# A change to a kernel

A Trainium2 kernel in Tile. Each change is traced through the code before it is run; then its result is given, and at the end why.

## The inputs

From the reference program:

~~~python
D_MODEL = 1024
BATCH = 1
SEQ = 256
DEPTH = 2
DEC_BATCH = 8
DEC_SEQ = 1
PAST_LEN = 2048
PAGE_SIZE = 128
N_EVEN = (DEPTH + 1) // 2
N_ODD = DEPTH // 2
D_FF = 2816
NORM_EPS = 1e-6
Q_BLOCK = 128
NEG_INF = -1e30
GDN_HEADS = 4
GDN_DK = 128
GDN_DV = 128
GDN_QK = GDN_HEADS * GDN_DK
GDN_VW = GDN_HEADS * GDN_DV
GDN_CONV_DIM = 2 * GDN_QK + GDN_VW
CONV_W = 4
GDN_CHUNK = 64
DIFF_HEADS = 4
DIFF_DQK = 64
DIFF_DV = 2 * DIFF_DQK
DIFF_QK = DIFF_HEADS * 2 * DIFF_DQK
DIFF_VW = DIFF_HEADS * DIFF_DV
DIFF_EPS = 1e-5
EVEN_IN = GDN_CONV_DIM + GDN_VW + 2 * GDN_HEADS + 2 * DIFF_QK + DIFF_VW
EVEN_OUT = GDN_VW + DIFF_VW
MLA_HEADS = 8
MLA_NOPE = 128
MLA_ROPE = 64
MLA_V = 128
Q_LORA = 384
KV_LORA = 256
ROPE_THETA = 10000.0
MLA_IN = Q_LORA + KV_LORA + MLA_ROPE
MLA_OUT = MLA_HEADS * MLA_V
MLA_SCALE = (MLA_NOPE + MLA_ROPE) ** -0.5
kernel_name = 'hybrid_gdn_diff_mla_macaron_step'
~~~

The reference program's inputs, by name, type and shape:

~~~text
x_prompt: float32 [1, 256, 1024]
x_sample: float32 [8, 1, 1024]
state_gdn_conv: float32 [1, 8, 3, 1536]
state_gdn_rec: float32 [1, 8, 4, 128, 128]
cache_diff_k: float32 [1, 160, 128, 8, 64]
cache_diff_v: float32 [1, 160, 128, 4, 128]
cache_mla_ckv: float32 [1, 160, 128, 256]
cache_mla_kpe: float32 [1, 160, 128, 64]
page_table: int32 [8, 16]
ffn_norm: float32 [2, 2, 1024]
mix_norm: float32 [2, 1024]
ffn_w_gate: float32 [2, 2, 1024, 2816]
ffn_w_up: float32 [2, 2, 1024, 2816]
ffn_w_down: float32 [2, 2, 2816, 1024]
even_w_in: float32 [1, 1024, 3592]
gdn_conv_w: float32 [1, 4, 1536]
gdn_a_log: float32 [1, 4]
gdn_dt_bias: float32 [1, 4]
gdn_norm: float32 [1, 128]
diff_lambda: float32 [1, 4, 64]
diff_subln: float32 [1, 128]
even_w_out: float32 [1, 1024, 1024]
mla_w_in: float32 [1, 1024, 704]
mla_q_norm: float32 [1, 384]
mla_w_uq: float32 [1, 384, 1536]
mla_kv_norm: float32 [1, 256]
mla_w_ukv: float32 [1, 256, 2048]
mla_w_out: float32 [1, 1024, 1024]
final_norm: float32 [1024]
~~~

## The kernel

This version passes the check below. Parts that the changes do not touch are left out, as marked.

~~~python
import math
from contextlib import ExitStack
import numpy as np
import concourse.bass as bass
import concourse.tile as tile
from concourse import mybir
from concourse._compat import with_exitstack
F32 = mybir.dt.float32
F32R = mybir.dt.float32r
BF16 = mybir.dt.bfloat16
I32 = mybir.dt.int32
AF = mybir.ActivationFunctionType
OP = mybir.AluOpType
AX = mybir.AxisListType
D = 1024
KD = 8
NP = 256
NS = 8
NT = NP + NS
FF = 2816
MF = FF // 128
NEG = -1e30
EPS = 1e-6
PAST = 2048
LAM_INIT = 0.8 - 0.6 * math.exp(-0.3 * 0)
MLA_SCALE = (128 + 64) ** -0.5
MAGIC = float(0x5F3759DF)
N_RAW = 2
BONUS = 150.0
# ... lines 30 to 36 stand in the diff
    p = np.arange(128)
    j64 = np.arange(64)
    cols, off = [], {}
    def add(name, a):
        a = np.asarray(a, np.float32).reshape(128, -1)
        off[name] = (sum(c.shape[1] for c in cols), a.shape[1])
        cols.append(a)
    same = (p[:, None] // 64) == (p[None, :] // 64)
    add("tri", same & (p[:, None] <= p[None, :]))
    add("bones", same)
    add("par", np.stack([p < 64, p >= 64], 1))
    q = p % 64
    r32 = np.arange(32)
    add("E", q[:, None] == j64[None, :])
    add("MI", q[:, None] <= j64[None, :])
    add("M1T", (q[:, None] // 2 == j64[None, :] // 2) & (q[:, None] % 2 == 0) & (j64[None, :] % 2 == 1))
    for s in (2, 4, 8, 16, 32):
        add(f"M{s}", (q[:, None] // (2 * s) == j64[None, :] // (2 * s)) & ((q[:, None] // s) % 2 == 1)
            & ((j64[None, :] // s) % 2 == 0))
    add("causal", np.concatenate([np.zeros((128, 128)), np.where(p[None, :] <= p[:, None], 0.0, NEG)], 1))
    add("mapsel", np.stack([(np.arange(8)[None, :] == 2 * h + (p[:, None] >= 64)) for h in range(4)], 1))
    add("maskH", np.where(p[None, :] % 8 == p[:, None] % 8, 0.0, NEG))
    add("selH", p[None, :] % 8 == p[:, None] % 8)
    add("selhM", (p[:, None] % 32 < 8) & ((p[:, None] % 32) // 2 == np.arange(4)[None, :]))
    add("odd", np.stack([p % 2 == 0, p % 2 == 1], 1))
    add("oh", np.broadcast_to(np.arange(63)[None, :] == 31, (128, 63)))
    add("h4", p[:, None] % 4 == np.arange(4)[None, :])
    b = np.arange(64)
    add("selfm", np.where((b[None, :] // 8 == b[None, :] % 8) & (p[:, None] < 8), 0.0, NEG))
    shm = np.arange(128)
    add("hmk", np.broadcast_to(shm % 8 == 2 * (shm // 8 % 4) + shm // 64, (128, 128)))
    add("ohb", p[:, None] == r32[None, :] % 8)
    add("rsel", np.stack([(r32 % 8 == 4 * t + p[:, None] // 32) & (r32 // 8 == p[:, None] % 4) for t in range(2)], 1))
    add("ilo", np.stack([p % 32 // 4 == 1, p % 32 // 4 != 1], 1))
    return np.concatenate(cols, 1), off
def _consts1():
    p = np.arange(128)
    cols, off = [], {}
    def add(name, a):
        a = np.asarray(a, np.float32).reshape(128, -1)
        off[name] = (sum(c.shape[1] for c in cols), a.shape[1])
        cols.append(a)
    inv = np.exp(np.float32(-math.log(10000.0)) * np.arange(0, 64, 2, dtype=np.float32) / np.float32(64)).astype(np.float32)
    pos = np.concatenate([np.arange(NP), np.full(NS, PAST)]).astype(np.float32)
    ang = (pos[None, :] * inv[p % 32][:, None]).astype(np.float32)
    sgn = np.where(p % 64 < 32, -1.0, 1.0)[:, None]
    add("cos", np.cos(ang.astype(np.float64)))
    add("sin", np.sin(ang.astype(np.float64)) * sgn)
    add("causal", np.concatenate([np.zeros((128, 128)), np.where(p[None, :] <= p[:, None], 0.0, NEG)], 1))
    add("maskH", np.where(p[None, :] % 8 == p[:, None] % 8, 0.0, NEG))
    add("selH", p[None, :] % 8 == p[:, None] % 8)
    add("selhM", (p[:, None] % 32) == np.arange(8)[None, :])
    b = np.arange(64)
    add("selfm", np.where((b[None, :] // 8 == b[None, :] % 8) & (p[:, None] < 8), 0.0, NEG))
    return np.concatenate(cols, 1), off
C0, OFF0 = _consts0()
C1, OFF1 = _consts1()
NCST = max(C0.shape[1], C1.shape[1])
VOFF = {}
_n = 0
for _name, _w in (("ffn", 32), ("mix", 16), ("fin", 8), ("cw", 48), ("dtb", 4), ("alog", 4), ("gn", 1),
                  ("sub", 1), ("qn", 3), ("kvn", 2), ("pi", 1)):
# ... lines 99 to 105 stand in the diff
B_UKV = N_BLOCKS - 352 - 176 - 64 - 32
RAW = range(B_UKV, B_UKV + 32)
class Op:
    def __init__(self, seq, thread, eng):
        self.seq, self.thread, self.eng = seq, thread, eng
        self.calls, self.acc = [], []
class Thread:
    def __init__(self, gen, prio, flow=False, bonus=0.0):
        self.gen, self.prio, self.flow, self.bonus = gen, prio, flow, bonus
        self.q = {}
        self.time, self.names, self.end, self.over = 0.0, (), 0.0, False
        self.marks = []
    def pending(self):
        return any(self.q.values())
class Virtual:
    def __init__(self, name, slots):
        self.name, self.slots, self.at, self.over = name, slots, None, False
class Slots:
    SHIFT = 20
    def __init__(self, clk, pool, name, n, shape):
        self.clk = clk
        self.real = [pool.tile(shape, F32, tag=f"{name}{i}", name=f"{name}{i}", bufs=1) for i in range(n)]
        self.owner = [None] * n
    def tile(self, keep=False):
        c, p = self.clk, self.real[0]
        v = Virtual(f"v{len(c.virtual)}", self)
        ap = bass.AP(p.tensor, len(c.virtual) << self.SHIFT, p.ap)
        c.virtual.append(v)
        if not keep and c.cur:
            c.segment.append(v)
        return ap
    def idle(self):
        w = self.clk.waiting
        return [i for i, o in enumerate(self.owner) if o is None or (o.over and not w.get(o.name))]
    def since(self, i, eng):
        o, c = self.owner[i], self.clk
        return c.last_use(c.reg.get(o.name, ()), eng) if o else 0.0
    def first(self, eng):
        return min((self.since(i, eng), i) for i in self.idle())
    def bind(self, v, eng):
        v.at = self.first(eng)[1]
        o = self.owner[v.at]
        self.clk.prev[v.name] = o.name if o else None
        self.owner[v.at] = v
class Clock:
    TOL = 60.0
    AHEAD = 12
    MARGIN = 60.0
    def __init__(self):
        self.free, self.reg, self.prev, self.rings = {}, {}, {}, {}
        self.pipe = self.hw = 0.0
        self.columns = {}
        self.spare = None
        self.seq = 0
        self.cur = self.atom = None
        self.waiting = {}
        self.done = {}
        self.virtual, self.segment = [None], []
    def virt(self, ap):
        return self.virtual[ap.offset >> Slots.SHIFT] if self.tracked(ap) else None
    def real(self, x):
        v = self.virt(x)
# ... lines 168 to 185 left out
            def tile(self, shape, dt, tag="", name="", bufs=bufs):
                t = pool.tile(shape, dt, tag=tag or name, name=name or tag, bufs=bufs)
                ring = clk.rings.setdefault((id(pool), tag or name), [])
                clk.prev[t.tensor.name] = ring[-bufs] if len(ring) >= bufs else None
                ring.append(t.tensor.name)
                return t
# ... lines 192 to 467 left out
def hybrid_trunk_kernel(ctx: ExitStack, tc: tile.TileContext, wall, xT, wba, vecs, cst0, cst1, ident_d, convst,
# ... lines 469 to 475 left out
    sb = clk.pool(ctx.enter_context(tc.tile_pool(name="sb", bufs=1)), 1)
    wp = clk.pool(ctx.enter_context(tc.tile_pool(name="wp", bufs=1)), 1)
    tmp = clk.pool(ctx.enter_context(tc.tile_pool(name="tmp", bufs=1)), 1)
    pp = clk.pool(ctx.enter_context(tc.tile_pool(name="pp", bufs=1, space=bass.MemoryType.PSUM)), 1)
    ctx.enter_context(tc.manual_schedule())
    banks = {t: Slots(clk, pp, "ps_" + t, n, [128, 512]) for t, n in (("pa", 2), ("pc", 1), ("pd", 3))}
    po, pe = (pp.tile([128, 512], F32, tag="ps_" + t, name="ps_" + t, bufs=1) for t in ("po", "pe"))
# ... lines 483 to 487 left out
    def small(name, w, bufs=3):
        return sb.tile([128, w], F32, tag="sm_" + name, name=name, bufs=bufs)
# ... lines 490 to 505 left out
                    self.raw[self.u] = wp.tile([128, 2048], F32, tag="raw", name="raw", bufs=N_RAW)
# ... lines 507 to 601 left out
    pt = sb.tile([128, 8 * NS], I32, name="pt")
# ... lines 603 to 611 left out
        return tuple(sb.tile([128, KD, NT], dt, tag=t, name="w" + t) for t in tags)
# ... lines 613 to 630 left out
    def sum_rows(out, tiles, i=0):
        for j, a in enumerate(tiles):
            mm(out, ones[:, 0:32], a, start=j == 0, stop=j == len(tiles) - 1, tile_position=(0, 32 * i))
    def norm_sums(n, c, scale, eps):
# ... lines 635 to 638 left out
        tr = t1(288, True)
        V.transpose(tr[0:m], nss[0:m])
        yield
        y = rsqrt(tr[0:m].rearrange("p (a b) -> p a b", b=32)[:, :, 0], 9, m)
        free(tr)
# ... lines 644 to 680 left out
    def run(*threads):
        loaders = [x.thread for x in ([LK] if LV is LK else [LK, LV])]
        clk.run([t if isinstance(t, tuple) else (t, False, 0.0) for t in threads], [W.thread] + loaders)
    def wait(*names):
        yield names
# ... lines 686 to 780 left out
    def finish_y():
        s = small("dss", 3, 1)
# ... lines 783 to 803 left out
    ptk = sb.tile([128, 2, 8 * NS], I32, name="ptk")
    class Loader:
        def __init__(self, name, width, index, slots):
            self.name, self.width, self.index = name, width, index
            self.tiles, self.slot, self.free = [], [], []
            self.retired, self.lent = set(), set()
            self.thread = Thread(None, 50)
            self.load(slots)
        def add(self, slots):
            service(self.thread, self.load, slots)
        def load(self, slots):
            self.free += slots
            while self.free and len(self.tiles) < len(self.index):
                slot = self.free.pop(0)
                if isinstance(slot, bass.AP):
                    t = slot
                else:
                    pool, tag, shape = slot
                    self.lent.add(tag)
                    t = pool.tile(shape, F32, tag=tag, name=self.name, bufs=1)
                    if len(shape) > 2:
                        t = t.rearrange("p a b -> p (a b)")
                    t = t[:, 0:self.width]
                src, ix = self.index[len(self.tiles)]
                G.indirect_dma_start(out=t, out_offset=None, in_=src, in_offset=bass.IndirectOffsetOnAxis(ap=ix, axis=0))
                self.tiles.append(t)
                self.slot.append(slot)
                done.add((self.name, len(self.tiles) - 1))
        def release(self, *ns):
            slots = [self.slot[n] for n in ns if not isinstance(self.slot[n], bass.AP)]
            self.lent -= {s[1] for s in slots}
            self.add([s for s in slots if s[1] not in self.retired])
            self.settle()
        def settle(self):
            if self.retired and not self.lent & self.retired:
                clk.done[self.name + " retired"] = 0.0
        def retire(self, tags):
            self.retired.update(tags)
            self.free = [s for s in self.free if isinstance(s, bass.AP) or s[1] not in self.retired]
            self.settle()
        def wait(self, *ns):
            yield tuple((self.name, n) for n in ns)
            yield clk.arrival([self.tiles[n] for n in ns])
    def scores(b, w, load, parts, SM, ready, cc, P, pT):
        n = w.shape[1] // len(parts)
        sp = ps("pc", True)
        for i, part in enumerate(parts):
            yield from load.wait(*part)
            for s in range(n):
                with clk.group():
                    for g in range(4):
                        mm(sp[32 * g:32 * g + 32, 0:128], w[:, n * i + s, :], load.tiles[part[g]][:, s * 128:s * 128 + 128],
                           start=i + s == 0, stop=n * i + s == w.shape[1] - 1, tile_position=(0, 32 * g))
            load.release(*part)
        yield from wait(ready)
        mm(sp[:, 128:136], ident, SM[:, b, :], start=True, stop=True)
        m = small("tm", 1)
        V.tensor_reduce(m, sp[:, 0:136], axis=AX.X, op=OP.max)
        yield
        t = sp[:, 256:384]
        T.transpose(t, m.to_broadcast([128, 128]), ident)
        mk = small("mk", 128, 1)
        V.tensor_tensor(mk, t, cc("maskH"), OP.add)
        M = small("tM", 1)
        V.tensor_reduce(M, mk, axis=AX.X, op=OP.max, negate=True)
        sm = small("tsm", 1)
        S.activation(P[:, 0:136], sp[:, 0:136], AF.Exp, bias=M, accum_out=sm)
        V.transpose(pT, P)
        mm(sp[:, 384:385], cc("selH"), sm, start=True, stop=True)
        r = small("tr", 1)
        V.reciprocal(r, sp[:, 384:385])
        free(sp)
        return r
    def weigh(o, pT, load, strips, vs, dv):
        w = dv // 4
        for v, tiles in enumerate(strips):
            per = 4 // len(tiles)
            yield from load.wait(*tiles)
            with clk.group():
                if v == 3:
                    for j in range(4):
                        mm(o[32 * j:32 * j + 8, w * j:w * j + w], pT[0:8, 128:136], vs[0:8, w * j:w * j + w], start=False, stop=False,
                           tile_position=(0, 32 * j))
                for j in range(4):
                    mm(o[32 * j:32 * j + 8, 0:dv], pT[:, 32 * j + 8 * v:32 * j + 8 * v + 8],
                       load.tiles[tiles[j // per]][:, j % per * dv:(j % per + 1) * dv],
                       start=v == 0, stop=v == 3, tile_position=(0, 32 * j))
            load.release(*tiles)
    Q.dma_start(o_convold, convraw)
    state["xw"] = new_xw()
    stc = sb.tile([128, 12, 8], F32, name="stc")
    lamn = sb.tile([128, 1], F32, name="lamn")
    gexp = sb.tile([128, 4], F32, name="gexp")
    S.activation(lamn, ones[:, 0:1], AF.Tanh)
    rs = Rstd(1.0 / D, EPS)
    def boot():
        rs.sums = ps("pd", True)
        for k in range(KD):
            hilo(state["xw"][0][:, k, :], state["xw"][1][:, k, :], x[:, k, :], vc("ffn", k))
            q = t1()
            if k % 2:
                S.activation(q, x[:, k, :], AF.Square)
            else:
                G.tensor_tensor(q, x[:, k, :], x[:, k, :], OP.mult)
            mm(rs.sums[0:32, 0:NT], ones[:, 0:32], q, start=k == 0, stop=k == KD - 1)
            yield 0.0
        rs.set(None)
    def early():
        V.tensor_scalar(pt, pt, 32.0, vc("pi"), op0=OP.mult, op1=OP.add)
        for i in range(2):
            V.tensor_scalar(ptk[:, i, :], pt, 2.0, float(i), op0=OP.mult, op1=OP.add)
        yield
        t, cv = t1(96).rearrange("p (a b) -> p a b", a=12), cvs.rearrange("p (a i b) -> p a i b", a=12, i=3)
        cw = vc("cw", 0, 48).rearrange("p (a i) -> p a i", i=4)
        G.tensor_tensor(stc, cv[:, :, 0, :], cw[:, :, 0:1].to_broadcast([128, 12, 8]), OP.mult)
        for i in (1, 2):
            G.tensor_tensor(t, cv[:, :, i, :], cw[:, :, i:i + 1].to_broadcast([128, 12, 8]), OP.mult)
            G.tensor_tensor(stc, stc, t, OP.add)
        free(cvs)
        yield
        lv = lamv.rearrange("p (i d) -> p i d", i=4)
        t = t1(128).rearrange("p (i d) -> p i d", i=2)
        V.tensor_tensor(t, lv[:, 0::2, :], lv[:, 1::2, :], OP.mult)
        free(lamv)
        s = small("lams", 2)
        V.tensor_reduce(s, t, axis=AX.X, op=OP.add)
        e = small("lame", 2)
        S.activation(e, s, AF.Exp)
        V.scalar_tensor_tensor(lamn, e[:, 1:2], -LAM_INIT, e[:, 0:1], op0=OP.add, op1=OP.subtract)
        S.activation(gexp, vc("alog", 0, 4), AF.Exp)
        yield
    kvp = ExitStack()
    kv0 = clk.pool(kvp.enter_context(tc.tile_pool(name="kv0", bufs=1)), 1)
    index, KT, VT_ = [], {}, {}
    def keys(b):
        KT[b] = [range(len(index) + i, len(index) + i + 4) for i in (0, 4)]
        index.extend((kpool, ptk[:, i, 4 * b + g:4 * b + g + 1]) for i in range(2) for g in range(4))
# ... lines 941 to 951 stand in the diff
        return [t[:, i * 1056:i * 1056 + w] for i in range(t.shape[1] // 1056)]
    def extra(pool, tag, w, dk=KD):
        return halves(pool.tile([128, dk, NT], F32, tag=tag, name=tag), w)
    side = {}
    for i, a in enumerate(extra(sb, "ya", 1024) + extra(sb, "yb", 1024)):
        side[1 + i] = lambda a=a: LK.add([a])
    for i in range(N_KV):
        side[5 + i] = lambda i=i: LK.add([(kv0, f"kv{i}", [128, 1024])])
    run(boot(), urgent(rs.thread()), early(), flow(ffn(0, "mix", 0, rs, side=side)))
    def mixer0():
        with tc.tile_pool(name="m0", bufs=1) as mp_:
            mp = clk.pool(mp_, 1)
            xh, xl = state["xw"]
            rs = Rstd(1.0 / D, EPS, acc=state["acc"])
            def c0(name, i=0, n=None):
                o, w = OFF0[name]
                return cst[:, o + i:o + (i + n if n else w)]
            W.limit = (B_M0 + 224) // PIECE
            dqkv = mp.tile([128, 12, NT], F32, name="dqkv")
            DQ, DK, DV = dqkv[:, 0:4, :], dqkv[:, 4:8, :], dqkv[:, 8:12, :]
            VT = mp.tile([128, 2, 512], F32, name="VT")
            S2 = mp.tile([128, 12, NT], F32, name="S2")
            Q0, K0, V0 = S2[:, 0:4, :], S2[:, 4:8, :], S2[:, 8:12, :]
            MX = mp.tile([128, 512], F32, name="MX")
            CP = mp.tile([128, 12, 11], F32, name="CP")
            def proj():
                first = yield from lead(xh, xl, ("pa", "pa", "pd", "pc"))
                rb = yield from rs.get()
                for name in WIN:
                    if name == "z0":
                        yield from wait("vtok")
                    if first:
                        p = first.pop(0)
                    else:
                        p = ps("pa", True)
                        block(p[:, :NT], xh, xl, range(0, 4), True, False)
                        yield
                        block(p[:, :NT], xh, xl, range(4, 8), False, True)
                    g, h = name[:-1], int(name[-1])
                    if g == "dq":
                        V.scalar_tensor_tensor(DQ[:, h, :], p[:, :NT], 0.125, rb, op0=OP.mult, op1=OP.mult)
                    elif g == "dk":
                        V.tensor_tensor(DK[:, h, :], p[:, :NT], rb, OP.mult)
                    elif g == "dv":
                        V.tensor_tensor(DV[:, h, :], p[:, :NT], rb, OP.mult)
                    elif g == "z":
                        a, t = t1(), t1()
                        V.tensor_tensor(a, p[:, :NT], rb, OP.mult)
                        S.activation(t, a, AF.Tanh, scale=0.5)
                        V.scalar_tensor_tensor(DV[:, h, :], t, 1.0, a, op0=OP.add, op1=OP.mult)
                    else:
                        i = {"gq": 0, "gk": 4, "gv": 8}[g] + h
                        w = vc("cw", 4 * i, 4)
                        r = t1(NT + 3)
                        G.memset(r[:, 0:3], 0.0)
                        V.tensor_tensor(r[:, 3:NT + 3], p[:, :NT], rb, OP.mult)
                        y, t = t1(), t1()
                        S.activation(y, r[:, 3:NT + 3], AF.Copy, scale=w[:, 3:4])
                        S.activation(t[:, 0:NP], r[:, 0:NP], AF.Copy, scale=w[:, 0:1])
                        for j in (1, 2):
                            V.scalar_tensor_tensor(y[:, 0:NP], r[:, j:j + NP], w[:, j:j + 1], y[:, 0:NP],
                                                   op0=OP.mult, op1=OP.add)
# ... lines 1014 to 1064 left out
            egl = mp.tile([128, 2, 8], F32, name="egl")
            SS = mp.tile([128, 4, 128], F32, name="SS")
            def gdn():
                yield from wait("gk3", ("dsc", 0))
                for base, n0 in ((4, "gk"), (0, "gq")):
                    yield from wait(n0 + "3")
# ... lines 1071 to 1074 left out
                yield from wait("ba")
                ba = state["ba"]
                bp = ps("pd")
                for t in range(3):
                    m = 128 if t < 2 else NS
# ... lines 1080 to 1083 left out
                V.tensor_copy(bt[0:NS, 2, :], bp[0:NS, 16:24])
# ... lines 1085 to 1105 left out
                gp = small("gp", 16, 1)
# ... lines 1107 to 1109 left out
                gc = small("gc", 8, 1)
                V.tensor_copy(gc, cp[:, 0:8])
                gd = small("gd", 8, 1)
                V.tensor_tensor(gd, cp[:, 8:16], gc, OP.subtract)
                eg = small("eg", 8, 1)
                S.activation(eg, gc, AF.Exp)
                ekd = small("ekd", 8, 1)
# ... lines 1117 to 1120 left out
                kbc = small("kbc", 8, 1)
                V.tensor_tensor(kbc, bet8, eg, OP.mult)
                vbc = small("vbc", 8, 1)
# ... lines 1124 to 1161 left out
                yield from wait("gv3")
# ... lines 1163 to 1246 left out
            def gdn_s():
                yield from wait("gb", "gv3", "proj")
                wk, vT = (wp.tile([128, 2 * PIECE * 128], F32, tag=f"whl{i}", name=n, bufs=1) for i, n in enumerate(("gsw", "gsv")))
                recs = [a for t in ("xh", "xl") for h in extra(sb, t, 1056) for a in (h[:, 0:512], h[:, 512:1024])]
                for b in range(NS):
                    Q.dma_start(v3(recs[b], 4), rec[b])
                KK, QQ, KH, VV = (wk[:, 256 * i:256 * i + 256] for i in range(4))
                gr = mp.tile([128, 768], F32R, name="gsr")
# ... lines 1255 to 1260 left out
                gb = small("mfs", 64, 1)
# ... lines 1262 to 1267 left out
                egs = small("egs", 32, 1)
# ... lines 1269 to 1272 left out
                rs = small("grs", 4, 1)
                V.tensor_reduce(rs, t.rearrange("p (a c) -> p a c", a=4), axis=AX.X, op=OP.add)
                er = small("ger", 2, 1)
                S.activation(er, rs[:, 0:2], AF.Exp)
                he = small("ghe", 8, 1)
                V.tensor_tensor(he.rearrange("p (t h) -> p t h", t=2), c0("h4")[:, None, :].to_broadcast([128, 2, 4]),
                                er[:, :, None].to_broadcast([128, 2, 4]), OP.mult)
                hn = small("ghn", 8, 1)
# ... lines 1281 to 1286 left out
                kh = small("gkh", 32, 1)
# ... lines 1288 to 1290 left out
                                kh.rearrange("p (h b) -> p b h", h=4), OP.subtract)
                kq = t1(256)
                V.tensor_tensor(kq, KK, QQ, OP.mult)
                p = ps("pd")
                for t in range(2):
                    mm(p[:, t:t + 1], kq[:, 128 * t:128 * t + 128], ones[:, 0:1], start=True, stop=True)
                qk = small("gqk", 2, 1)
                V.tensor_copy(qk, p[:, 0:2])
                p = ps("pd")
                for t in range(2):
                    T.transpose(p[:, 128 * t:128 * t + 128], KH[:, 128 * t:128 * t + 128], ident)
                    T.transpose(p[:, 256 + 128 * t:384 + 128 * t], VV[:, 128 * t:128 * t + 128], ident)
                S.activation(kT, p[:, 0:256], AF.Copy)
                S.activation(vT, p[:, 256:512], AF.Copy)
                yield
                for t in range(2):
                    r4 = recs[4 * t:4 * t + 4]
                    def against(a):
                        p = ps("pd")
                        with clk.group():
                            for j in range(4):
                                c = 128 * t + 32 * j
                                mm(p[32 * j:32 * j + 32, :], a[:, c:c + 32], r4[j], start=True, stop=True, tile_position=(0, 32 * j))
                        return p
                    pk = against(KK)
                    tc_ = slice(128 * t, 128 * t + 128)
                    d, o = t1(128, True), t1(128, True)
                    for h in range(4):
                        V.scalar_tensor_tensor(d, pk[:, 128 * h:128 * h + 128], hn[:, 4 * t + h:4 * t + h + 1], d if h else vT[:, tc_],
                                               op0=OP.mult, op1=OP.add)
                    V.tensor_scalar(d, d, rs[:, 2 + t:3 + t], None, op0=OP.mult)
                    V.tensor_scalar(o, d, qk[:, t:t + 1], None, op0=OP.mult)
                    yield
                    pq = against(QQ)
                    for j in range(4):
                        e = egs.rearrange("p (h b) -> p h b", h=4)[:, :, 4 * t + j]
                        G.tensor_tensor(v3(r4[j], 4), v3(r4[j], 4), e[:, :, None].to_broadcast([128, 4, 128]), OP.mult)
                    for h in range(4):
                        V.scalar_tensor_tensor(o, pq[:, 128 * h:128 * h + 128], he[:, 4 * t + h:4 * t + h + 1], o, op0=OP.mult, op1=OP.add)
                    dh, dl = t1(128), t1(128)
                    S.activation(dh.bitcast(F32R), d, AF.Copy)
                    V.tensor_tensor(dl, d, dh, OP.subtract)
                    V.tensor_scalar(dl, dl, c0("ilo", 0, 1), None, op0=OP.mult)
                    V.scalar_tensor_tensor(dl, dh, c0("ilo", 1, 1), dl, op0=OP.mult, op1=OP.add)
                    V.tensor_tensor(v3(dx, 4), dl[:, None, :].to_broadcast([128, 4, 128]), c0("h4")[:, :, None].to_broadcast([128, 4, 128]), OP.mult)
                    free(d)
                    yield
                    for j in range(4):
                        rr = slice(32 * j, 32 * j + 12)
                        p = ps("pd")
                        mm(p, kT[rr, tc_], dx[rr, :], start=True, stop=True, tile_position=(32 * j, 0))
                        V.tensor_tensor(r4[j], r4[j], p, OP.add)
                        Q.dma_start(o_recs[4 * t + j], v3(r4[j], 4))
                    p = ps("pd")
                    T.transpose(p[:, 0:128], o, ident)
                    V.tensor_copy(Q0[:, :, NP + 4 * t:NP + 4 * t + 4], p[:, 0:128].rearrange("p (j i h) -> p i h j", j=4, h=4)[:, 0])
                    free(o)
                    yield
                done.add("gdns")
                LK.add(extra(sb, "xh", 1024) + extra(sb, "xl", 1024))
            VS = MX[0:8]
            SM = mp.tile([128, 8, 8], F32, name="SM")
# ... lines 1353 to 1359 stand in the diff
                    gr = slice(32 * g, 32 * g + 32)
                    q = QR[gr].rearrange("p s (h b) -> p s h b", h=4)[:, :, :, b:b + 1].to_broadcast([32, 4, 4, 8])
                    V.tensor_tensor(QW[b % 2][gr, :, :, g, :], q, c0("hmk")[gr].rearrange("p (s h m) -> p s h m", s=4, h=4), OP.mult)
            def dpv():
                yield from wait("dq3")
                V.tensor_copy(QSV, DQ[:, :, NP:NT])
                for s in range(4):
                    for g in range(4):
                        (V.tensor_copy if g % 2 else S.copy)(QR[32 * g:32 * g + 32, s, :],
                                                             DQ[32 * s:32 * s + 32, :, NP:NT])
                q_weights(0)
                done.add("qs")
                yield from wait("dk3")
                Q.dma_start(o_k, DK)
                pr = small("prs", 32, 1)
                V.tensor_tensor(pr.rearrange("p (h b) -> p h b", h=4), QSV, DK[:, :, NP:NT], OP.mult)
                yield
                p = ps("pd")
                for h in range(4):
                    mm(p[0:8, 0:8], c0("mapsel", 8 * h, 8), pr[:, 8 * h:8 * h + 8], start=h == 0, stop=h == 3)
                V.tensor_copy(SM, c0("selfm").rearrange("p (b c) -> p b c", b=8))
                V.tensor_tensor(SM[0:8], SM[0:8], p[0:8, None, 0:8].to_broadcast([8, 8, 8]), OP.add)
                done.add("self")
                yield from wait("dv3")
                Q.dma_start(o_v, DV)
                for b in range(2):
                    p = ps("pd")
                    for h in range(4):
                        T.transpose(p[:, h * 128:h * 128 + 128], DV[:, h, b * 128:b * 128 + 128], ident)
                    S.activation(VT[:, b, :], p, AF.Copy)
                    yield
                p = ps("pd")
                for h in range(4):
                    T.transpose(p[0:8, h * 128:h * 128 + 128], DV[:, h, NP:NT], ident)
                V.tensor_copy(VS, p[0:8, :])
                done.add("vtok")
                yield
            def diff_p():
                yield from wait("vtok")
                for h in range(4):
                    at = {}
                    for qb in range(2):
                        nk = 128 * (qb + 1)
                        pm = ps("pd"), ps("pd")
                        for m in range(2):
                            mr = slice(m * 64, m * 64 + 64)
                            mm(pm[m][:, 0:nk], DQ[mr, h, qb * 128:qb * 128 + 128], DK[mr, h, 0:nk], start=True, stop=True)
                        s = mp.tile([128, 512], F32, tag="dps", name="dps", bufs=1)
                        s3 = s[:, 0:2 * nk].rearrange("p (m k) -> p m k", m=2)
                        for m in range(2):
                            V.tensor_tensor(s3[:, m, :], pm[m][:, 0:nk], c0("causal")[:, 256 - nk:256], OP.add)
                        mx = small("dmx", 2)
                        V.tensor_reduce(mx, s3, axis=AX.X, op=OP.max, negate=True)
                        sm = small("dsm", 2)
                        for m in range(2):
                            S.activation(s3[:, m, :], s3[:, m, :], AF.Exp, bias=mx[:, m:m + 1], accum_out=sm[:, m:m + 1])
                        yield
                        V.reciprocal(sm, sm)
                        V.tensor_tensor(sm[:, 1:2], sm[:, 1:2], lamn, OP.mult)
                        V.tensor_scalar(s3[:, 1, :], s3[:, 1, :], sm[:, 1:2], None, op0=OP.mult)
                        V.scalar_tensor_tensor(s3[:, 0, :], s3[:, 0, :], sm[:, 0:1], s3[:, 1, :], op0=OP.mult, op1=OP.add)
                        yield
                        p = ps("pd")
                        for kb in range(qb + 1):
                            T.transpose(p[:, kb * 128:kb * 128 + 128], s[:, kb * 128:kb * 128 + 128], ident)
                        a = mp.tile([128, 256], F32, tag="dat", name="dat", bufs=2)
                        S.activation(a[:, 0:nk], p[:, 0:nk], AF.Copy)
                        at[qb] = a
                        yield
                    p = ps("pd")
                    for qb in range(2):
                        for kb in range(qb + 1):
                            mm(p[:, qb * 128:qb * 128 + 128], VT[:, kb, h * 128:h * 128 + 128], at[qb][:, kb * 128:kb * 128 + 128],
                               start=kb == 0, stop=kb == qb)
                    S.activation(DQ[:, h, 0:NP], p[:, 0:NP], AF.Copy)
                    yield
                done.add("diffp")
            def diff_s():
                G.memset(QW[0], 0.0)
                for a, _ in PE_:
                    G.memset(a[:, 136:160], 0.0)
                V.memset(po, 0.0)
                coef = small("coef", 1, 1)
                V.scalar_tensor_tensor(coef, c0("odd", 1, 1), lamn, c0("odd", 0, 1), op0=OP.mult, op1=OP.add)
# ... lines 1444 to 1452 stand in the diff
                    if b + 1 < NS:
                        q_weights(b + 1)
                    done.add(("dsc", b))
                    yield
            def diff_v():
# ... lines 1458 to 1464 stand in the diff
                    ob = mp.tile([128, 512], F32, tag="fob", name="ob", bufs=1)
                    V.tensor_tensor(ob.rearrange("p (h f) -> p h f", h=4), po.rearrange("p (h f) -> p h f", h=4),
                                    wsel[:, :, None].to_broadcast([128, 4, 128]), OP.mult)
                    done.add(("dpv", b))
                    yield
                    p = ps("pd")
                    for h in range(4):
                        mm(p[32 * h:32 * h + 32, 0:128], c0("oh", 31 - b, 32), ob[:, h * 128:h * 128 + 128], start=True, stop=True,
                           tile_position=(0, 32 * h))
                    if b == 0:
                        V.tensor_copy(AO, p[:, 0:128])
                    else:
                        V.tensor_tensor(AO, AO, p[:, 0:128], OP.add)
                    yield
                done.add("diffs")
                yield
            def out_half(mix, xw, acc):
                for m in range(KD):
                    o = ps("pa")
                    block(o[:, :NT], *mix, range(4), True, True)
                    if xw is None:
                        V.tensor_tensor(x[:, m, :], x[:, m, :], o[:, :NT], OP.add)
                    else:
                        x_update(m, o[:, :NT], 1.0, xw, "ffn", 8, acc)
                    yield 0.0
            def post_g():
                yield from wait("gdnp", "gdns", "proj", "kv retired")
                mh, ml = mix = mixed("ya")
                W.resume()
                def app(i, r):
                    V.scalar_tensor_tensor(Q0[:, i, :], Q0[:, i, :], vc("gn"), r[:, :NT], op0=OP.mult, op1=OP.mult)
                    V.scalar_tensor_tensor(Q0[:, i, :], Q0[:, i, :], 0.5, DV[:, i, :], op0=OP.mult, op1=OP.mult)
                    hilo(mh[:, i, :], ml[:, i, :], Q0[:, i, :])
                yield from head_norm([Q0[:, i, :] for i in range(4)], 1.0, 1.0 / 128, EPS, app)
                yield from out_half(mix, None, None)
                done.add("outg")
            def post_d():
                yield from wait("diffp", "gdnp")
                mh, ml = mix = mixed("yb")
                def app(i, r):
                    a = DQ[:, i, 0:NP]
                    V.scalar_tensor_tensor(a, a, vc("sub"), r[:, :NP], op0=OP.mult, op1=OP.mult)
                    V.tensor_scalar(a, a, 1.0 - LAM_INIT, None, op0=OP.mult)
                    hilo(mh[:, i, 0:NP], ml[:, i, 0:NP], a)
                yield from head_norm([DQ[:, i, :] for i in range(4)], 1.0, 1.0 / 128, 1e-5, app)
                yield from wait("diffs")
                ss = small("dss", 3, 1)
                sq = t1(128)
                S.activation(sq, AO, AF.Square, accum_out=ss[:, 0:1])
                V.tensor_scalar(ss[:, 1:2], ss[:, 0:1], 1.0 / 128, 1e-5, op0=OP.mult, op1=OP.add)
                r = rsqrt(ss[:, 1:2], 1)
                V.tensor_scalar(AO, AO, r, 1.0 - LAM_INIT, op0=OP.mult, op1=OP.mult)
                p = ps("pd")
                T.transpose(p[:, 0:128], AO, ident)
                q = p[:, 0:128].rearrange("p (h b) -> p h b", h=4)[:, :, 0:8]
                hilo(mh[:, :, NP:NT], ml[:, :, NP:NT], q, vc("sub"))
                yield from wait("outg")
                h2, l2 = new_xw()
                acc = sb.tile([128, NT], F32, tag="acc", name="acc", bufs=2)
                yield from out_half(mix, (h2, l2), acc)
                state["xw"], state["acc"] = (h2, l2), acc
            run(urgent(rs.thread()), urgent(post_d(), 40.0), diff_p(), diff_s(), diff_v(), urgent(gdn_s(), 80.0), urgent(gdn(), 80.0), dpv(), flow(proj(), 0.0), post_g())
# ... lines 1527 to 1529 left out
    LK = Loader("mk", 1280, [(kpepool, pt[:, 4 * b + g:4 * b + g + 1]) for b in range(NS) for g in range(4)],
                [])
    LV = Loader("mv", 1024, [(ckvpool, pt[:, 4 * (NS + b) + g:4 * (NS + b) + g + 1]) for b in range(NS) for g in range(4)],
                [])
    side = {1 + i: lambda i=i: LK.add([(kv1, f"mk{i}", [128, 1280])]) for i in range(N_MK)}
    side.update({N_MK + 1 + i: lambda i=i: LV.add([(kv1, f"mv{i}", [128, 1024])]) for i in range(N_MV)})
    for i, a in enumerate(extra(sb, "ya", 1024) + extra(sb, "yb", 1024)):
        side[16 + i] = lambda a=a: LV.add([a])
# ... lines 1538 to 1542 left out
    def mixer1():
        with tc.tile_pool(name="m1", bufs=1) as mp_:
            mp = clk.pool(mp_, 1)
# ... lines 1546 to 1552 left out
            CK = mp.tile([128, 2, NT], F32, name="CK")
            KZ = mp.tile([128, 2, NT], F32, name="KZ")
            G.memset(KZ, 0.0)
            CT = mp.tile([128, 3, 256], F32, name="CT")
            QLt = [mp.tile([128, KD, NT], F32, name="QA"), None]
            def qlat(h, c):
                return QLt[h // 4][:, 2 * (h % 4) + c, :]
            QP = mp.tile([128, 4, NT], F32, name="QP")
            CQ = mp.tile([128, KD, NT], F32R, tag="QB", name="CQ")
# ... lines 1562 to 1578 left out
            def bulk1():
# ... lines 1580 to 1616 left out
                LV.add(extra(sb, "xl", 1024))
# ... lines 1618 to 1648 left out
                LV.add([(wp, f"whl{i}", [128, 2 * PIECE * 128]) for i in range(N_SPL)])
                QLt[1] = mp.tile([128, KD, NT], F32, tag="QB", name="QB")
                for h in range(8):
# ... lines 1652 to 1657 left out
                    if h == 7:
                        LV.add(extra(sb, "xh", 1024))
                    yield
            def tok():
                yield from wait("ck")
                for b in range(3):
                    m = 128 if b < 2 else NS
# ... lines 1665 to 1670 left out
            def mla_p():
                yield from wait("ql1", "tok")
                for hg in range(2):
                    for qb in range(2):
# ... lines 1675 to 1677 left out
                        for g in range(4 // per):
# ... lines 1679 to 1686 left out
                            s = mp.tile([128, 512], F32, tag="mps", name="mps", bufs=2)
                            s3 = v3(s, per)
                            V.tensor_tensor(s3, v3(p, per), c1("causal")[:, 256 - nk:256][:, None, :].to_broadcast([128, per, nk]), OP.add)
                            mx, sm = small("mmx", 4), small("msm", 4)
# ... lines 1691 to 1697 left out
                            for kb in range(qb + 1):
                                if kb not in pt_:
                                    pt_[kb] = mp.tile([128, 512], F32, tag="mpt", name="mpt", bufs=3)
# ... lines 1701 to 1712 left out
                done.add("mp")
            QR = mp.tile([128, 10, 8, 8], F32, name="QR")
            QW = [mp.tile([128, 10, 4, 8], F32, name=f"QW{i}") for i in range(2)]
            PE_ = [(mp.tile([128, 160], F32, name=f"P{i}"), mp.tile([128, 160], F32, name=f"PT{i}")) for i in range(2)]
            SM = mp.tile([128, 8, 8], F32, name="SM")
# ... lines 1718 to 1725 left out
            def q_rope():
                yield from wait("qp")
                quarters(lambda s, gr: (QR[gr, 8 + s % 2, s // 2::2, :], QP[32 * s:32 * s + 32, :, NP:NT]))
            def mla_s():
                for a in QW:
                    G.memset(a, 0.0)
                for a, _ in PE_:
                    G.memset(a[:, 136:160], 0.0)
                V.memset(po, 0.0)
                for i in range(2):
                    yield from wait(f"ql{i}")
                    quarters(lambda s, gr: (QR[gr, s:8:4, 4 * i:4 * i + 4, :],
                                            QLt[i][32 * s:32 * s + 32, :, NP:NT].rearrange("p (h c) b -> p c h b", c=2)))
                yield from wait("qp")
                q_weights(0)
                for b in range(NS):
                    P, pT = PE_[b % 2]
                    if b > 1:
                        yield from wait(("mpv", b - 2))
                    r_ = yield from scores(b, QW[b % 2].rearrange("p s g h -> p s (g h)"), LK,
                                           [range(4 * b, 4 * b + 4)], SM, "mself", c1, P, pT)
                    state["inv", b] = r_
                    if b + 1 < NS:
# ... lines 1749 to 1751 left out
            def mla_self():
                yield from wait("ql0", "ql1", "qp", "ck")
                fp = ps("pd")
                fq = fp[0:32, 0:64].rearrange("p (b h) -> p b h", b=8)
                for j in range(2):
                    pr = small("mpr", 64, 2).rearrange("p (b h) -> p b h", b=8)
# ... lines 1758 to 1761 left out
                pr = small("mpr", 64, 2).rearrange("p (b h) -> p b h", b=8)
# ... lines 1763 to 1766 left out
                fs = small("mfs", 64, 1).rearrange("p (b h) -> p b h", b=8)
                V.tensor_tensor(fs[0:32], fq, c1("selhM")[0:32, None, :].to_broadcast([32, 8, 8]), OP.mult)
                sf = small("msf", 8, 1)
# ... lines 1770 to 1774 left out
            def mla_v():
                for b in range(NS):
                    yield from wait(("msc", b), "tok")
                    r_ = state["inv", b]
                    yield from weigh(po, PE_[b % 2][1], LV, [[4 * b + v] for v in range(4)], CT[:, 2, :], 256)
                    wsel = small("twsel", 8)
                    V.tensor_scalar(wsel, c1("selhM"), r_, None, op0=OP.mult)
                    oc = t1(keep=True)
                    S.activation(oc[:, 0:256], po[:, 0:256], AF.Copy)
# ... lines 1784 to 1794 left out
            def tail():
                yield from wait("mp", "ms")
# ... lines 1797 to 1821 left out
def _pack(inp):
# ... lines 1823 to 1833 left out
    base = {"gq": 0, "gk": 512, "gv": 1024, "z": 1536, "dq": 2056, "dk": 2568, "dv": 3080}
    sel = np.concatenate([w[:, base[n[:-1]] + 128 * int(n[-1]):][:, :128] for n in WIN], 1)
# ... lines 1836 to 1862 left out
def _layout(inp):
# ... lines 1864 to 1870 left out
    tab = inp["page_table"].reshape(NS, 4, 4)
    ptab = np.concatenate([np.repeat(a.reshape(4 * NS, 4).T, 32, axis=0) for a in (tab, tab.transpose(0, 2, 1))], 1)
# ... lines 1873 to 1927 left out
~~~

## The check

Each version is built for the chip and then run in the instruction-level simulator with its race detector on. The run must end, and the outputs must be finite and agree with the reference within bounds. A version can fail by a data race, a semaphore race, a deadlock, NaN or inf, wrong values, a read of memory that it has not written, or a refusal by the build. The simulator fills memory that was never written with NaN and refuses most reads of bytes that still belong to an earlier tile. Tile gives a tile its slot at its first write; tiles of one tag take their slots in the order in which the code first writes them, while other ready work may be reordered; a deadlock over slots is found when the kernel is built.

## Change 1, to the kernel above

~~~diff
--- before.py
+++ after.py
@@ -30,7 +30,8 @@
 PIECE = 4
 N_SPL = 6
 LOOK = 5
-N_KV = 15
+N_KV = 14
+LEAD = 4
 N_MK, N_MV = 10, 2
 SCRATCH = 4096
 def _consts0():
@@ -99,7 +100,7 @@
     VOFF[_name] = (_n, _w)
     _n += _w
 NV = _n
-WIN = [n + str(h) for n in ("dq", "dk", "dv", "gk", "gq", "gv", "z") for h in range(4)]
+WIN = [n + str(h) for n in ("dq", "dk", "gk", "gq", "dv", "gv", "z") for h in range(4)]
 N_BLOCKS = 352 + 176 + 224 + 64 + 2 * (352 + 176) + 56 + 48 + 16 + 16 + 64 + 352 + 176
 B_M0 = 352 + 176
 N_UNITS = (N_BLOCKS + 15) // 16
@@ -941,11 +942,12 @@
     def values(b):
         VT_[b] = [range(len(index) + i, len(index) + i + 2) for i in (0, 2, 4, 6)]
         index.extend((vpool, ptk[:, i, 4 * (NS + b) + g:4 * (NS + b) + g + 1]) for g in range(4) for i in range(2))
-    keys(0)
+    for b in range(LEAD):
+        keys(b)
     for b in range(NS):
-        if b + 1 < NS:
-            keys(b + 1)
         values(b)
+        if b + LEAD < NS:
+            keys(b + LEAD)
     LK = LV = Loader("kv", 1024, index, [])
     def halves(t, w):
         t = t.rearrange("p a b -> p (a b)")
@@ -1353,7 +1355,7 @@
             QSV = mp.tile([128, 4, 8], F32, name="QSV")
             QR = mp.tile([128, 4, 32], F32, name="QR")
             QW = [mp.tile([128, 4, 4, 4, 8], F32, name="QW")] * 2
-            PE_ = [(mp.tile([128, 160], F32, name=f"P{i}"), mp.tile([128, 160], F32, name=f"PT{i}")) for i in range(2)]
+            PE_ = [(mp.tile([128, 160], F32, name=f"P{i}"), mp.tile([128, 160], F32, name=f"PT{i}")) for i in range(LEAD)]
             AO = mp.tile([128, 128], F32, name="AO")
             def q_weights(b):
                 for g in range(4):
@@ -1444,9 +1446,9 @@
                 state["coef"] = coef
                 yield from wait("qs")
                 for b in range(NS):
-                    P, pT = PE_[b % 2]
-                    if b > 1:
-                        yield from wait(("dpv", b - 2))
+                    P, pT = PE_[b % LEAD]
+                    if b >= LEAD:
+                        yield from wait(("dpv", b - LEAD))
                     r_ = yield from scores(b, QW[b % 2].rearrange("p s h g m -> p (s h) (g m)"), LK,
                                            KT[b], SM, "self", c0, P, pT)
                     state["inv", b] = r_
@@ -1458,7 +1460,7 @@
                 for b in range(NS):
                     yield from wait(("dsc", b), "vtok")
                     r_ = state["inv", b]
-                    yield from weigh(po, PE_[b % 2][1], LV, VT_[b], VS, 512)
+                    yield from weigh(po, PE_[b % LEAD][1], LV, VT_[b], VS, 512)
                     V.tensor_tensor(r_, r_, state["coef"], OP.mult)
                     wsel = small("wsel", 4)
                     V.tensor_scalar(wsel, c0("selhM"), r_, None, op0=OP.mult)
~~~

### Trace

1. The hunks, in order.
 - `N_KV` goes 15 to 14 and `LEAD = 4` is new: loader tags `kv0`..`kv13`, each [128, 1024] F32.
 - `WIN`: `dv` moves behind `gk` and `gq`. This touches the weight block order, the projection order, and the times of "dv3" and "vtok".
 - `keys`/`values` order: keys 0..3 first, then V0, K4, V1, K5, and so on. It touches `index`, `KT` and `VT_`.
 - `PE_` grows from 2 to 4 pairs of [128, 160] F32 in mixer0.
 - `diff_s` uses `PE_[b % LEAD]` and waits `("dpv", b - LEAD)` only for `b >= LEAD`.
 - `diff_v` reads `PE_[b % LEAD][1]`.

2. Space. Two more pairs cost 4 x 640 = 2560 bytes per partition. One fewer `kv` tile returns 4096 bytes. The net is a saving of 1536 bytes, so nothing grows.

3. `WIN`. `_pack` slices with `base[n[:-1]] + 128 * int(n[-1])` for each name of `WIN`, and `proj` parses the same names, so weights and consumers move together. Does `z`, which overwrites `DV`, still come after the value transposes? `z` is last, and `if name == "z0": yield from wait("vtok")` still stands before it. `dv` precedes `z`, so "vtok" can be reached. The first four blocks, which `lead` computes, stay `dq0`..`dq3`. No cycle appears here.

4. Index list. The first loop adds K0..K3, tiles 0..31. Then b=0 adds V0 as 32..39 and K4 as 40..47; b=1 adds V1 as 48..55 and K5 as 56..63; b=3 adds V3 and K7; b=4..7 add values only. That makes 8 keys and 8 values, each once. `KT[b]` and `VT_[b]` take their ranges from `len(index)` before the extend, so they name the right tiles.

5. Can the loader starve? Slots: 14 plus 4 halves of `ya`/`yb` (8 x 264 = 2112 = 2 x 1056) make 18. Tiles 0..17 load at once: K0, K1 and two of K2. The halves hold tiles 0..3 and `release` leaves them out, so scores(0) gives back 4, and tiles 18..21 follow. scores(1) brings 22..29, scores(2) brings 30..37, and scores(3) brings 38..45. All of V0 is therefore loaded after scores(3) without help from `diff_v`. scores(4) waits for `("dpv", 0)`, which needs 32..39 only. The loader itself makes progress.

6. `P`/`pT` reuse. scores(4) writes pair 0 after `("dpv", 0)`, which `diff_v` adds after weigh(0) has emitted its reads of `pT`. The same holds for b=7 and pair 3, behind `("dpv", 3)`. The memset `for a, _ in PE_: G.memset(a[:, 136:160], 0.0)` now covers all four P tiles, so `V.transpose(pT, P)` reads only written columns. Settled.

7. `QW` is one tile used twice. `q_weights(b + 1)` is emitted after scores(b) has emitted its matmuls, as part of the same thread. Its order does not depend on `LEAD`.

8. What else passes from `scores` to `diff_v`? `r = small("tr", 1)` is returned, kept as `state["inv", b] = r_`, and used later: `V.tensor_tensor(r_, r_, state["coef"], OP.mult)` and the `wsel` multiply. `small` has `bufs=3`. How many of these are live at once? Formerly scores(b) waited for `("dpv", b - 2)`. At `V.reciprocal` of b=3, r_1 had been consumed, so r_0 was long dead and 3 slots sufficed. Now scores(3) waits for no `dpv` at all. r_0, r_1, r_2 and r_3 can all be live: four tiles on three slots.

9. First trips. r_0, r_1 and r_2 take slots 0, 1 and 2. r_3 is first written by `V.reciprocal(r, sp[:, 384:385])` in scores(3) and needs slot 0. Slot 0 is released only after every accessor of r_0, and the last of those are the two DVE instructions in `diff_v` after weigh(0). Which comes first in the emitted program? scores(3) needs tiles 24..31, while weigh(0) needs 32..39 and "vtok", and the new `WIN` delays "vtok". Tiles 38 and 39 are issued only after scores(2) has released its last part, when K3 was issued earlier. scores(3) thus has its data first.

10. Middle trip, in case the first pair happens to be ordered well. scores(4) needs K4 (40..47) and `("dpv", 0)`, and it reuses the slot of r_1. r_1 is read only after weigh(1), which needs V1 (48..55), loaded behind K4. The eight V1 tiles are 512 KiB each. At about 358 GB/s of HBM bandwidth, as the Trainium skill's page on DMA gives it, that is roughly 12 µs after K4. The same pattern repeats with scores(5)/r_2, scores(6)/r_3 and scores(7)/r_4: K(b+3) always precedes V(b). Escaping would need every weigh(b) to be emitted before the reciprocal of scores(b+3), while the load order pushes the other way.

11. Could the kernel's own clock hold the reciprocal back? The printed `prev[...] = ring[-bufs]` records the predecessor, and `idle` looks at `waiting`, which concerns operations already created. The scheduler lines 192 to 467 are left out. Yet the readers of r_0 do not exist until `diff_v` gets past weigh(0), and a pool tile carries no `over` mark such as `Virtual` has. The printed lines hold no wait from scores(b+3) on the use of r_b.

12. What form does it take? `V.reciprocal` for r_3 stands in the VectorE stream before `V.tensor_tensor(r_0, ...)`. The slot of r_3 waits for r_0's release, the release waits for that later VectorE instruction, and `tc.manual_schedule()` makes VectorE issue its instructions in the order written. That is a cycle over a slot, found at build. No silent overwrite occurs, since the release depends on all accessors.

13. Other tags in the pair. `tm`, `tM`, `tsm` and `mk` live and die inside one scores call. `wsel` (3 bufs) and `ob` belong to `diff_v` alone. `coef` is made once. PSUM `pc` is freed before scores returns, and `po` is written only by weigh after its memset. mixer1 keeps `b % 2` with `("mpv", b - 2)`, so its `tr` use remains within three.

14. Weighing. Loader order, P/PT pairs and `WIN` hold up. The lookahead of four was carried to `PE_` but not to the `tr` ring of three. The expected result is a slot deadlock at build, met before any value is computed. It is nearly unavoidable given the load order; the only doubt is the emission order chosen by the unseen clock code.

Verdict before the run: it deadlocks (chance of passing: 8 in 100).

### Result

The version deadlocked.

~~~text
DeadlockException: Deadlock detected!
Tile raw_3627 (needed by I-3678, InstDMACopy from kernel.py::379) is waiting for a slot of tag 'raw' (without tag= or offset=, a tile's tag is its name) of pool 'wp' (bufs=2); all of that tag's slots are held by raw_3015, raw_3205.
Tile tr_3589 (needed by I-3640, InstReciprocal from kernel.py::379) is waiting for a slot of tag 'sm_tr' of pool 'sb' (bufs=3); all of that tag's slots are held by tr_3028, tr_3190, tr_3372.
If the tiles on a line above must be live at the same time, raise bufs= for their tag or give some of them another tag.
  line 1913, in kernel: with tile.TileContext(nc) as tc:
~~~

## Trying a fix

Steps 8 to 12 found this fault: tr_3589, for I-3640, is the fourth result on sm_tr (bufs=3), behind tr_3028, tr_3190 and tr_3372. The raw_3627 line, with raw_3015 and raw_3205 holding bufs=2, is likely the weight stream stalled behind it. The ring needs LEAD slots.

~~~diff
--- before.py
+++ after.py
@@ -872,5 +872,5 @@
         V.transpose(pT, P)
         mm(sp[:, 384:385], cc("selH"), sm, start=True, stop=True)
-        r = small("tr", 1)
+        r = small("tr", 1, LEAD)
         V.reciprocal(r, sp[:, 384:385])
         free(sp)
~~~

Four slots hold r_0 to r_3. The reciprocal of scores(4) comes after ("dpv", 0), so the last use of r_0 already stands before it, and so on to r_7. The extra one-column slot fits in the 1536 bytes that the change saved. mixer1 keeps its distance of two. The main risk is the raw line: its cause lies partly in left-out lines, and a separate fault there would now show. Chance of passing: 80 in 100.

The patched version passed the check.

The pass confirms that four `tr` slots suffice in the simulator; the patched version was not run on a chip. The patch cures the fault for the check. It gives up nothing of the lookahead and adds no wait, only one slot. The message names tiles and not `b`, so it does not tell whether `tr_3589` is r_3 or a later result; the count is the same either way. The 1536 bytes are saved in the pools `kv0` and `m0` alone, while the new slot stands in `sb`, which mixer1 also uses; that it fits there too is shown by the build. The try guessed that the `raw` line was a stall behind the first fault, since the lines that read the `raw` tiles are left out; the pass with `raw` unchanged agrees. No hunk was tested alone.

## Why change 1 failed

The rule, which comes from the message, is that when all of a tag's slots are held, a new tile of that tag waits until one of them is released. A release follows the last access of the tile, and for a `scores` result that access stands in another thread, `diff_v`.

Before the change, `scores(b)` followed `("dpv", b - 2)`, so at most r_(b-1) and its own result were still needed, and three slots sufficed. With the wait on `("dpv", b - LEAD)`, up to `LEAD` results are live.

On a chip. The build stops while the instructions are being ordered, so no program exists and nothing reaches a chip.

The trace in hindsight. Steps 8 and 9 decided it: four live results on the three `tr` slots, with K3 (tiles 24 to 31) loaded before the end of V0 (tiles 38 and 39). The recount of 18 loader slots holds. One sentence of step 9 is too strong: tiles 38 and 39 come only after the sixth key part is released if `weigh(0)` has released nothing by then. `weigh` also calls `load.release(*tiles)`, and once "vtok" is done its first three strips could free six slots and bring tiles 34 to 39 sooner. The conclusion does not need that sentence, since K3 precedes V0 in `index` either way.

Step 11 rested on left-out scheduler lines, as did the emission order in steps 9 and 12; the result settles that nothing there holds the reciprocal back. The trace did not foresee the `raw` line. The pass of the patched version bears out the conclusions of steps 3 to 7 on `WIN`, the index list, the loader, the `P`/`PT` pairs and `QW` in the simulator.

To carry over. When a producer thread is allowed to run further ahead of its consumer, count the live copies of every tile handed between them, returned small results included, against the `bufs` of each tag, and not only the buffers that the change resizes.
